# A change to a kernel

A Trainium2 kernel in raw Bass. Each change is traced through the code before it is run; then its result is given, and at the end why.

## The inputs

From the reference program:

~~~python
D_MODEL = 1024
BATCH = 1
SEQ = 1024
DEPTH = 2
GRID_W = 64
CTX_LEN = 256
W_CONV = D_MODEL
W_LRU = D_MODEL
W_EVEN = W_CONV + W_LRU
N_LRU_HEADS = 8
LRU_HEAD_DIM = W_LRU // N_LRU_HEADS
CONV_WIDTH = 31
CONV_PAD = (15, 15)
SHORT_CONV_WIDTH = 4
SHORT_CONV_PAD = (2, 1)
LRU_C = 8.0
W_POOL = 2 * D_MODEL
POOL_WINDOWS = (2, 4, 8, 16)
N_POOL_GROUPS = len(POOL_WINDOWS)
POOL_GROUP_DIM = W_POOL // N_POOL_GROUPS
N_EVEN = (DEPTH + 1) // 2
N_ODD = DEPTH // 2
RMS_EPS = 1e-6
LN_EPS = 1e-5
PLE_DIM = 256
N_MIXERS = 2
EPS = 1e-6
GLA_HEADS = 4
GLA_KEY_DIM = D_MODEL // 2
GLA_VAL_DIM = D_MODEL
GLA_DK = GLA_KEY_DIM // GLA_HEADS
GLA_DV = GLA_VAL_DIM // GLA_HEADS
GLA_GATE_RANK = 16
GLA_GATE_NORMALIZER = 16.0
GLA_CHUNK = 64
GLA_IN = 2 * GLA_KEY_DIM + 2 * GLA_VAL_DIM + GLA_GATE_RANK
FOX_HEADS = 16
FOX_WIDTH = D_MODEL
FOX_HD = FOX_WIDTH // FOX_HEADS
FOX_BLOCK = 128
FOX_IN = 4 * FOX_WIDTH + FOX_HEADS
N_GLA = (DEPTH + 1) // 2
N_FOX = DEPTH // 2
def setup_inputs(seed=0):
    out = dict(first_inputs(seed))
    for name, value in second_inputs(seed + 1).items():
        if name != "x":
            out[name + "_2"] = value
    return out
def setup_inputs(seed=0):
    import zlib
    import numpy as np
    out = dict(_drawn_inputs(seed))
    spreads = {}
    factors = {'ev_conv_b': 8.0,
     'ev_ln_g': 5.155,
     'ev_ln_b': 8.0,
     'ev_b_r': 8.0,
     'ev_b_i': 8.0,
     'od_scale': 2.907,
     'norm_mixer_2': 2.912,
     'gla_o_norm_2': 5.949,
     'fox_q_norm_2': 8.0,
     'fox_k_norm_2': 8.0,
     'ple_norm_2': 8.0,
     'final_norm_2': 2.715}
    for name, (base, spread) in spreads.items():
        noise = np.random.default_rng([zlib.crc32(name.encode()), seed]).standard_normal(out[name].shape)
        drawn = base * np.exp(spread * noise) if base else spread * noise
        out[name] = __import__('jax').numpy.asarray(drawn.astype(out[name].dtype))
    for name, factor in factors.items():
        out[name] = (out[name] * factor).astype(out[name].dtype)
    return out
~~~

## The kernel

This version passes the check below. Parts that the changes do not touch are left out, as marked.

~~~python
import numpy as np
import concourse.bass as bass
from concourse import mybir
F32, F32R, BF16 = mybir.dt.float32, mybir.dt.float32r, mybir.dt.bfloat16
ALU, ACT, AX = mybir.AluOpType, mybir.ActivationFunctionType, mybir.AxisListType
P = 128
D = 1024
T = 1024
C = 256
KT = D // P
TC = T + C
HALF = 512
# ... lines 13 to 54 left out
class Line:
# ... lines 56 to 66 left out
    def repeat(self, times, steps, body):
        start = self.base + self.k
        with self.eng.Fori(0, times) as i:
            self.base, self.k = start + i * steps, 0
            body(i)
            assert self.k == steps, (self.k, steps)
        self.base, self.k = start + times * steps, 0
def build(nc, dram, out):
# ... lines 75 to 80 left out
    def S(name):
        if name not in sems:
            sems[name] = nc.alloc_semaphore(name)
        return sems[name]
# ... lines 85 to 147 left out
    ps = nc.alloc_psum_tensor("ps", [P, 8, HALF], F32)
# ... lines 149 to 153 left out
    def bank(b, lo=0, hi=HALF):
# ... lines 155 to 250 left out
    STEPS_AT = {}
    for j, halves in enumerate((range(0, 5), range(5, 10), range(11, 18), range(18, 24))):
        STEPS_AT |= {h: (j, ks) for h, ks in spread(list(range(8)), list(halves)).items()}
    STEPS_AT |= {5: (1, [0, 1]), 6: (1, [2]), 7: (1, [3, 4]), 8: (1, [5]), 9: (1, [6, 7])}
    STEPS_LAST = {h: x for h, x in STEPS_AT.items() if h < 11}
    STEPS_LAST |= {h: (2, ks) for h, ks in spread(list(range(8)), list(range(11, 22))).items()}
# ... lines 257 to 274 left out
    def low_part(p, i, hh):
        if isinstance(p, int) and p == 7:
# ... lines 277 to 306 left out
    def _(sp):
# ... lines 308 to 329 left out
        def at_least(sem, v):
            if not isinstance(v, int) or v > 0:
                sp.wait_ge(S(sem), v)
                sp.sem_inc(S("begun"), 1)
# ... lines 334 to 351 left out
        def load_tile(name, i, j, at, w, widths, before=0):
            sp.wait_ge(S("w_split"), first[name] + before + j + i * len(widths) + 1)
            if name == "w_fox_in":
                sp.sem_inc(S("begun"), 1)
# ... lines 356 to 358 left out
        def fox_pair(i, widths):
            for j, w in enumerate(widths):
                if j == 3 and not (isinstance(i, int) and i == 0):
# ... lines 362 to 364 left out
            if isinstance(i, int) and i == 0:
# ... lines 366 to 369 left out
            if not (isinstance(i, int) and i == 0):
# ... lines 371 to 418 left out
    def _(pool):
# ... lines 420 to 427 left out
        def split_tile(name, i, j, w, widths, before):
            n = first[name] + before + j + i * len(widths)
            b = wbuf(name, j)
            if name == "w_gla_in" and j == 4:
                pool.wait_ge(S("g_att"), i + 1)
                for q in range(2):
                    pool.sem_inc(S("begun"), 1)
# ... lines 435 to 442 left out
            pool.sem_inc(S("begun"), 1)
# ... lines 444 to 498 left out
    def _(pe):
# ... lines 500 to 509 left out
        def project(s, dst, hi, lo, kts=8, off=0, kt0=0, ready=None, chunks=None, start=True, stop=True,
                    ks=None):
            for k in ks or range(kts):
# ... lines 513 to 515 left out
                for c0, cn, o in chunks or [(0, HALF, dst[:, 0:HALF]), (HALF, HALF, dst[:, HALF:2 * HALF])]:
                    src = o[1:] if isinstance(o, tuple) else (hi, lo)
                    o = o[0] if isinstance(o, tuple) else o
# ... lines 519 to 569 left out
        def two_tiles(name, after, tiles, evacuated, takes):
            steps = [(0, q, k) for q in range(2) for k in range(KT)]
            for k in range(KT + 4):
                steps += [(1, 0, k)] if k < KT else []
                steps += [(1, 1, k - 4)] if k >= 4 else []
            for c, q, k in steps:
# ... lines 576 to 761 left out
                        pe.wait_ge(S(ring), 2 * i + q + 1)
                    take(nm, i, j)
                    project(j % 2, slot(q), hi, lo, ready=ready if q == 0 else None, start=(p_ == 0),
                            stop=(p_ == len(parts) - 1)).then_inc(S("w_used"), 1)
                    j += 1
        def y_ready(part, k):
            pe.wait_ge(S("o_gs"), 8 * part + 2 + k + 1)
        def odd_groups(part):
            nm = "w_odd_in_" + "ab"[part]
            def group(i, chase=False):
                g = 2 * part + i
                act = lambda n: pe.wait_ge(S("o_act"), 8 * g + n)
                yev = lambda n: pe.wait_ge(S("o_y"), 4 * g + n)
                if chase:
                    act(7)
                    yev(3)
                    two_tiles("eout", nm, [(0, 0), (1, 2)], lambda c: half_added("eout", 12 + c),
                              [lambda: take(nm, i, 0), lambda: take(nm, i, 1)])
                for j in range(2 if chase else 0, 4):
                    (act, yev)[j % 2](7 + j // 2 if j % 2 == 0 else 3 + j // 2)
                    take(nm, i, j)
                    project(j % 2, slot(j), h_hi, h_lo).then_inc(S("w_used"), 1)
                for n, (kind, j) in enumerate(ODD_ORDER):
                    take(nm, i, 4 + n)
                    if kind == 0:
                        act((9, 11, 13, 14)[j])
                        project(n % 2, slot(2 * j % 4), h_hi, h_lo).then_inc(S("w_used"), 1)
                    else:
                        act(10) if j == 0 else act(12) if j == 1 else yev(3 + j)
                        if j == 0:
                            pe.wait_ge(S("o_d"), 4 * g + 4)
                        project(n % 2, slot((2 * j + 1) % 4), d_hi, d_lo, kts=4).then_inc(S("w_used"), 1)
            if part == 0:
                group(0, chase=True)
                group(1)
            else:
                with pe.Fori(0, 2) as i:
                    group(i)
            pe.wait_ge(S("w_used"), first["w_odd_out_" + "ab"[part]] + 2)
            end(pe)
        def out_phase(part, nm, after):
            out_pair(nm, 0, [(y_hi, y_lo, lambda k: y_ready(part, k))], "x_added", 2)
            with pe.Fori(0, 3) as i:
                out_pair(nm, i + 1, [(y_hi, y_lo, None)], "x_added", 2)
            pe.wait_ge(S("w_used"), first[after] + 2)
            end(pe)
        odd_groups(0)
        pe.wait_ge(S("o_y"), 4 * 1 + 7)
        out_phase(0, "w_odd_out_a", "w_odd_in_b")
        pe.wait_ge(S("x_added"), 2 + KT)
        odd_groups(1)
        pe.wait_ge(S("o_y"), 4 * 3 + 7)
        out_by_halves("oout_b", "w_odd_out_b", lambda c: (lambda k: y_ready(1, k)) if c == 0 else None, (y_hi, y_lo))
        def gla_free(c):
            half_added("oout_b", 12 + c)
        two_tiles("oout_b", "w_gla_rank", [(wbuf("w_gla_rank", 0), 4), (wbuf("w_gla_in", 0), 0)], gla_free,
                  [lambda: take("w_gla_rank", 0, 0), lambda: take("w_gla_in", 0, 0)])
        def gla_values(i):
            def part(blk, ks):
                o = bank(4 + blk // 2, blk % 2 * DV, (blk % 2 + 1) * DV)
                for k in ks:
                    c = slice(k % 4 * DV, (k % 4 + 1) * DV)
                    b = wbuf("w_gla_in", 2 + k // 4)
                    w1, w2 = wh[b][:, c], wl[b][:, c]
                    x1 = h_hi[:, k * T + blk * P:k * T + (blk + 1) * P]
                    x2 = h_lo[:, k * T + blk * P:k * T + (blk + 1) * P]
                    pe.matmul(o, x1, w1, start=(k == 0), stop=False)
                    pe.matmul(o, x1, w2, start=False, stop=False)
                    last = pe.matmul(o, x2, w1, start=False, stop=(k == KT - 1))
                return last
            take("w_gla_in", i, 2)
            for blk in range(0, 8, 2):
                part(blk, range(4))
            take("w_gla_in", i, 3)
            for blk in range(0, 8, 2):
                part(blk, range(4, 8))
            for blk in range(1, 8, 2):
                last = part(blk, range(8))
            return last
        def gla_head(i, begun=False):
# ... lines 842 to 848 stand in the diff
                                     alr[0:16, b * HALF:(b + 1) * HALF], start=True, stop=True)
                last.then_inc(S("g_lg"), 1)
            gates()
            for j in range(1 if begun else 0, 2):
                if begun:
                    half_added("oout_b", 15)
                take(nm, i, j)
                project(wbuf(nm, j), slot(j), h_hi, h_lo).then_inc(S("w_used"), 1)
            pe.wait_ge(S("g_ab"), i + 1)
            gla_values(i).then_inc(S("w_used"), 2)
            pe.wait_ge(S("g_kdec"), i + 1)
            for b in range(8):
                last = pe.matmul(slot(0)[:, b * P:(b + 1) * P], kin[:, b * P:(b + 1) * P],
                                 qin[:, b * P:(b + 1) * P], start=True, stop=True)
            last.then_inc(S("g_pe"), 1)
            for b in range(8):
                last = pe.transpose(slot(1)[:, b * P:(b + 1) * P], kdec[:, b * P:(b + 1) * P], ident)
            last.then_inc(S("g_pe"), 1)
            pe.wait_ge(S("g_kdt"), i + 1)
            for r in range(4):
                if r >= 2:
                    pe.wait_ge(S("g_st"), 16 * i + 4 * (r - 1) + 1)
                for c in range(4):
                    n = 4 * r + c
                    lo = 64 * (n % 2)
                    last = pe.matmul(kv_at(n), kdt[lo:lo + 64, (n // 2) * P:(n // 2 + 1) * P],
                                     vt[lo:lo + 64, (n // 2) * DV:(n // 2 + 1) * DV], start=True, stop=True)
                last.then_inc(S("g_kv"), 1)
                if r == 0:
                    pe.wait_ge(S("g_kdt"), i + 1)
                if r == 1:
                    pe.wait_ge(S("g_causal"), 2 * i + 2)
                if r in (1, 3):
                    for b in range(4 * (r // 2), 4 * (r // 2) + 4):
                        pe.wait_ge(S("g_st"), 16 * i + 2 * b + 2)
                        for v in range(2):
                            o = slot(v)[:, b * P:(b + 1) * P]
                            pe.matmul(o, vt[:, b * DV + v * P:b * DV + (v + 1) * P], att[:, b * P:(b + 1) * P],
                                      start=True, stop=False)
                            for c in range(2):
                                n = 2 * b + c
                                if n == 0:
                                    continue
                                last = pe.matmul(slot(v)[:, b * P + c * 64:b * P + c * 64 + 64],
                                                 st[:, (n % 8) * DV + v * P:(n % 8) * DV + (v + 1) * P],
                                                 qin[:, b * P + c * 64:b * P + c * 64 + 64], start=False, stop=(c == 1))
                        last.then_inc(S("g_o"), 1)
            pe.wait_ge(S("g_st"), 16 * i + 16)
            take(nm, i, 4)
            project(wbuf(nm, 4), slot(2), h_hi, h_lo).then_inc(S("w_used"), 1)
            pe.wait_ge(S("g_sq"), i + 1)
            for b in range(2):
                for v in range(2):
                    last = pe.matmul(bank(6 + b), ones, osq[:, v * T + b * HALF:v * T + (b + 1) * HALF],
                                     start=(v == 0), stop=(v == 1))
            last.then_inc(S("g_ss"), 1)
            take(nm, i, 5)
            pe.wait_ge(S("g_g0"), i + 1)
            project(wbuf(nm, 5), slot(2), h_hi, h_lo).then_inc(S("w_used"), 1)
        gla_head(0, begun=True)
        with pe.Fori(0, 3) as i:
            gla_head(i + 1)
        pe.wait_ge(S("w_used"), first["w_gla_out"] + 2)
        end(pe)
        pe.wait_ge(S("g_go"), 5)
        out_by_halves("gout", "w_gla_out", lambda c: (lambda k: pe.wait_ge(S("g_y"), k + 1)) if c == 0 else None,
                      (y_hi, y_lo))
        def ple(r, before):
            nm, name = f"w_ple_{r}", f"ple{r}"
            after = "w_fox_gate" if r == 0 else None
            base = first[nm]
            pe.wait_ge(S("p_split"), r + 1)
            for c in range(2):
                for m in range(8):
                    t = 8 * c + m
                    if t < 3:
                        half_added(before, (13, 15, 15)[t])
                    else:
                        pe.wait_ge(S("p_added"), 16 * r + t - 2)
                    o = bank(2 * (t % 3)), bank(2 * (t % 3) + 1)
# ... lines 929 to 948 left out
        def at_least(sem, v):
            if not isinstance(v, int) or v > 0:
# ... lines 951 to 965 left out
        def project_next(n, h, steps):
            if h not in steps:
                return
            j, ks = steps[h]
            if isinstance(n, int) and n == 0 and j == 0:
                return
            if ks and ks[0] == 0:
                if j == 0:
                    at_least("f_g", n)
                elif j < 3:
                    at_least("f_raw", 3 * n + j)
                else:
                    at_least("f_raw", 3 * n + 3)
                take("w_fox_in", n, j)
            for k in ks:
                last = project(j % 2, slot(3), h_hi, h_lo, ks=(k,))
            if ks and ks[-1] == 7:
                last.then_inc(S("w_used"), 1)
# ... lines 984 to 1001 left out
            B, (c, b, q0, q1) = pair_buf[par], queries(i)
            banks_free("S", p, i, like)
            r = 2 * set_of("S", like, i)
            keys, n = slice(b * P, (b + 1) * P), q1 - q0
            for hh in range(2):
                for x, y in (("kh", "qh"), ("kh", "ql"), ("kl", "qh")):
                    rows = slice(64 * hh, 64 * hh + 64)
                    last = pe.matmul(bank(r + hh, 0, n), B[x][rows, keys], B[y][rows, q0:q1],
                                     start=(x + y == "khqh"), stop=(x == "kl" and b < 4 * c))
            if b >= 4 * c:
                for hh in range(2):
                    last = pe.matmul(bank(r + hh, 0, P), tri[:, :], idb[:, :], start=False, stop=True)
            last.then_inc(S("f_st"), 1)
        def values(p, par, i):
            c, b, q0, q1 = queries(i)
            at_least("f_pl", 24 * p + 2 * i + 2)
            if i == 0:
                at_least("f_vl", p + 1)
            if b == 0:
                at_least("f_ln", 4 * p + 2 * c)
                at_least("f_yg", 4 * p + 2 * c)
            n = q1 - q0
            for hh in range(2):
                o = bank(4 + hh, q0 - c * HALF, q1 - c * HALF)
                x = 2 * (i % 2) + hh
                pe.matmul(o, v_block(0, b, hh), pth[x][:, 0:n], start=(b == 0), stop=False)
                pe.matmul(o, v_block(0, b, hh), low_part(p, i, hh)[:, 0:n], start=False, stop=False)
                last = pe.matmul(o, v_block(1, b, hh), pth[x][:, 0:n], start=False, stop=(b == 4 * c + 3))
            last.then_inc(S("f_pv"), 1)
        def norms(n, par, j, like):
            pe.wait_ge(S("f_sq"), 2 * n + j + 1)
            banks_free("N", n, j, like)
            r = 2 * set_of("N", like, j)
            x = pair_buf[par][("qh_f", "kh_f")[j]]
            for c in range(2):
                last = pe.matmul(bank(r + c), heads, x[:, c * HALF:(c + 1) * HALF], start=True, stop=True)
            last.then_inc(S("f_ss"), 1)
        def turn_values(p, like):
            pe.wait_ge(S("f_raw"), 3 * p + 3)
            banks_free("T", p, 0, like)
            o = slot(set_of("T", like, 0))
            for b in range(8):
                last = pe.transpose(o[:, b * P:(b + 1) * P], v_f[:, b * P:(b + 1) * P], ident)
            last.then_inc(S("f_vt"), 1)
        def early_out(t, ks):
            base = first["w_fox_out"]
            if ks[0] == 0:
                if t == 0:
                    pe.wait_ge(S("f_g"), 8)
                pe.wait_ge(S("w_split"), base + t + 3)
            last = project(wbuf("w_fox_out", t), None, h_hi, h_lo, chunks=[(0, HALF, out_bank("fout", t))], ks=ks,
                           ready=(lambda k: pe.wait_ge(S("yf_ready"), k + 1)) if t == 0 else None)
            if ks[-1] == KT - 1:
                last.then_inc(S("w_used"), 1)
        def window(p, par, like, attend=True, carry=True, project_more=True):
            n, npar = p + 1, 1 - par
            for h in range(24):
                if not attend and h == 10:
                    pe.wait_ge(S("f_c"), 1)
                    for b in range(8):
                        last = pe.transpose(bank(4, 16 * b, 16 * b + 16), fz[2][0:16, b * P:(b + 1) * P],
                                            ident[0:16, 0:16])
                    last.then_inc(S("f_ct"), 1)
                if attend and h % 2 == 0 and (project_more or h == 0):
                    scores(p, par, h // 2, like)
                if attend and h == 0:
                    if carry:
                        values(p - 1, 1 - par, NU - 1)
                    turn_values(p, like)
                if not project_more and h % 2 == 0 and h // 2 + 1 < NU:
                    scores(p, par, h // 2 + 1, like)
                if not project_more and h < KT:
                    if h == 0:
                        at_least("f_raw", 3 * p + 3)
                        take("w_fox_in", p, 3)
                    last = project(1, slot(3), h_hi, h_lo, ks=(h,))
                    if h == KT - 1:
                        last.then_inc(S("w_used"), 1)
                if not project_more and h in EARLY_AT:
                    early_out(*EARLY_AT[h])
# ... lines 1082 to 1093 stand in the diff
            window(2 * i + 1, 1, 1)
            window(2 * i + 2, 0, 2)
        window(5, 1, 1)
        window(6, 0, 2)
        window(7, 1, 7, project_more=False)
        values(7, 1, NU - 1)
        end(pe)
        early_out(1, (6, 7))
        pe.wait_ge(S("f_add"), 24 * 8)
        out_by_halves("fout", "w_fox_out", lambda c: lambda k: pe.wait_ge(S("yf_ready"), 8 * c + k + 1), (h_hi, h_lo),
                      done=2)
        ple(1, "fout")
        pe.wait_ge(S("w_used"), TILES + 2)
        end(pe)
        half_stats("ple1", 1)
        begin(pe, "end")
    @block.scalar
    def _(act):
        line = Line(act, S("act_line"))
        A = act.activation
        def rsqrt(dst, src, n, eps):
            line(A(dst, src, ACT.Ln, bias=eps[:, 0:1], scale=1.0 / n))
            return A(dst, dst, ACT.Exp, scale=-0.5)
        def p_load(layer):
            for k in range(2):
                r = (2 * layer + k) * P
                act.dma_start(pf[:, 2 * k:2 * k + 2, :],
                              dram["pT"][r:r + P, :].rearrange("p (c t) -> p c t", c=2)).then_inc(S("p_loaded"), 16)
        def half_rs(name, c):
            n = 2 * NORM[name] + c
            act.wait_ge(S("half_stats"), n + 1)
            o = half_factor(name, c)
            line(A(o, stat_bank(name, c), ACT.Ln, bias=eps6[:, 0:1], scale=1.0 / D))
            A(o, o, ACT.Exp, scale=-0.5).then_inc(S("half_rs"), 1)
        def squares_of(name, t, skip=()):
            n = 16 * NORM[name] + t
            if name in ADD:
                act.wait_ge(S("r_added"), 16 * ADD[name] + t + 1)
            else:
                act.wait_ge(S("p_added"), 16 * int(name[-1]) + t + 1)
            if t >= 2:
                act.wait_ge(S("half_sq_used"), n - 1)
            A(sq_half(t), xh(*divmod(t, 8)), ACT.Square).then_inc(S("half_sq"), 1)
        def half_rs2(c):
            act.wait_ge(S("rs2_in"), c + 1)
            line(A(th(3), th(3), ACT.Ln, bias=eps6[:, 0:1], scale=1.0 / D))
            A(th(3), th(3), ACT.Exp, scale=-0.5).then_inc(S("rs2"), 1)
        def half_high(name, c, k):
            n = h_base(name, c) + k
            act.wait_ge(S("n_scaled"), n + 1)
            if name == "eout":
                ins = A(hcol(h_hi, c, k), th(4 + k % 2), ACT.Identity, bias=modv[:, 48 + 2 * k:49 + 2 * k])
            else:
                ins = A(hcol(h_hi, c, k), th(4 + k % 2), ACT.Copy)
            ins.then_inc(S("n_high"), 1)
        def load_x(src):
            for c in range(2):
                act.dma_start(xr[:, 8 * c * HALF:8 * (c + 1) * HALF].rearrange("p (k t) -> p k t", k=KT),
                              src.rearrange("(k p) t -> p k t", p=P)[:, :, c * HALF:(c + 1) * HALF])\
                    .then_inc(S(f"x_half{c}"), 16)
        def store_x(c, k0, k1):
            act.dma_start(x_d.rearrange("(k p) t -> p k t", p=P)[:, k0:k1, c * HALF:(c + 1) * HALF],
                          xr[:, (8 * c + k0) * HALF:(8 * c + k1) * HALF].rearrange("p (k t) -> p k t", k=k1 - k0))\
                .then_inc(S("x_stored"), 16)
        act.wait_ge(S("vec_loaded"), 16)
        act.wait_ge(S("consts"), 1)
        A(silp[:, :].rearrange("p (k m) -> p k m", m=32)[:, :, 0:2],
          V("c", 0, 16).rearrange("p (k v) -> p k v", v=2), ACT.Silu).then_inc(S("silc"), 1)
        def mod_row(c):
            act.wait_ge(S("mod_used"), c + 1)
            if c >= 2:
                act.wait_ge(S("mod_turned"), c - 1)
            A(mrow[c % 2][:, :], bank(2 + c % 2) if c < NEARLY else bank(7 - c % 2), ACT.Copy).then_inc(S("mod_row"), 1)
        line(A(lt[0][:, :], V("lam", 0, 16), ACT.Abs))
        A(lt[0][:, :], lt[0][:, :], ACT.Exp, scale=-1.0).then_inc(S("lam_exp"), 1)
        for k in range(KT):
            act.wait_ge(S(("x_loaded", "x_more")[k // 4]), 16)
            if k >= 2:
                act.wait_ge(S("x_sq_used"), k - 1)
            A(squares[:, (k % 2) * T:(k % 2 + 1) * T], col(xr, k), ACT.Square).then_inc(S("x_sq"), 1)
# ... lines 1174 to 1413 left out
        act.wait_ge(S("f1_new"), 8)
# ... lines 1415 to 1422 left out
        for k in (0, 4):
            act.wait_ge(S("f1_new"), 8 + k + 4)
# ... lines 1425 to 1512 left out
        def at_least(sem, v):
            if not isinstance(v, int) or v > 0:
# ... lines 1515 to 1554 left out
        def weigh(p, par, i, like):
# ... lines 1556 to 1561 left out
            for hh in range(2):
                x = 2 * (i % 2) + hh
                act.wait_ge(S("f_exp"), 24 * p + 2 * i + hh + 1)
                if isinstance(p, int) and p == 7 and i > 1:
# ... lines 1566 to 1577 left out
        def window(p, par, like, attend=True, carry=True, project_more=True):
            n, npar = p + 1, 1 - par
            for h in range(24):
                raw_at = (5, 10, 22 if isinstance(n, int) and n == 7 else 18)
# ... lines 1582 to 1643 left out
    def _(dve):
# ... lines 1645 to 1742 left out
        def even_head(i, between):
# ... lines 1744 to 1770 left out
            acc, begun, last = [slot(2), slot(3)], [False, False], 0
            taps = CONV_FIRST if i is None else CONV
            for n, (j, a) in enumerate(taps):
                s, w = upad[:, j:j + T], V("conv_w", 8 * j + h)
                if not begun[a]:
# ... lines 1776 to 1791 left out
                begun[a], last = True, a
# ... lines 1793 to 1953 left out
            v3 = lambda t: t[:, :].rearrange("p (r c) -> p r c", c=80)
            for i in range(2):
                g = 2 * part + i
                w0 = first[nm] + 2 + 12 * i
                if i == 1:
                    dve.wait_ge(S("w_used"), w0)
                for j in range(4):
                    for b in range(2):
                        dve.wait_ge(S("o_u"), 8 * g + 2 * j + b + 1)
                        bufs = [pa, pb]
                        line(TT_(v3(pa)[:, :, 1:80], v3(up)[:, :, 0:79], v3(up)[:, :, 1:80], ALU.add))
                        cur, a, z = 0, 1, 80
                        for e in range(g):
                            s = 1 << e
                            a, z = a + s, z - s
                            line(TT_(v3(bufs[1 - cur])[:, :, a:z], v3(bufs[cur])[:, :, a - s:z - s],
                                     v3(bufs[cur])[:, :, a + s:z + s], ALU.add))
                            cur = 1 - cur
                        p3 = v3(bufs[cur])[:, :, 8:72]
                        rc = V("rcount", 64 * g, 64).unsqueeze(1).to_broadcast((P, 8, 64))
                        line(TT_(p3, p3, rc, ALU.mult))
                        o3 = v3(bufs[1 - cur])[:, :, 8:72]
                        line(TT_(o3, p3, v3(up)[:, :, 8:72], ALU.subtract))
                        dve.sem_inc(S("o_up"), 1)
                        dh = d_hi[:, j * T + b * HALF:j * T + (b + 1) * HALF]
                        dl = d_lo[:, j * T + b * HALF:j * T + (b + 1) * HALF]
                        r3 = lambda t: t.rearrange("p (r c) -> p r c", c=64)
                        line(dve.tensor_copy(r3(dh), o3))
                        line(TT_(r3(dl), o3, r3(dh).bitcast(F32), ALU.subtract))
                    dve.sem_inc(S("o_d"), 1)
                for j in range(4):
                    dve.wait_ge(S("w_used"), w0 + 5 + ODD_ORDER.index((1, j)))
                    dve.wait_ge(S("o_act"), 8 * g + 13 + j)
                    t = gs[j % 2][:, :]
                    m = 4 * i + j
                    STT(out=t, in0=slot((2 * j + 1) % 4), scalar=V("od_scale", 8 * part + m), in1=t,
                        op0=ALU.mult, op1=ALU.mult).then_inc(S("o_y"), 1)
                    dve.wait_ge(S("o_y"), 4 * g + j + 5)
                    line(dve.tensor_copy(col(y_hi, m), t))
                    line(TT_(col(y_lo, m), t, col(y_hi, m).bitcast(F32), ALU.subtract))
                    dve.sem_inc(S("o_gs"), 1)
            end(dve)
        begin(dve, "odd_a")
        dve.sem_inc(S("o_gs"), 2)
        line(dve.memset(up[:, :], 0.0))
        dve.sem_inc(S("o_up"), 1)
        odd_groups(0)
        begin(dve, "oout_a")
        residual(lambda m: mod(1, 0, 2, m), "w_odd_out_a")
        end(dve)
        begin(dve, "odd_b")
        odd_groups(1)
        begin(dve, "oout_b")
        fg2, fgn = lt[0][:, 0:8], lt[1][:, 0:8]
        line(TT_(fg2, V("final_g", 0, 8), V("final_g", 0, 8), ALU.mult))
        line(TT_(fgn, V("final_g", 0, 8), V("norm_mixer", 0, 8), ALU.mult))
        def both_norms(c):
            half_rs("oout_b", c)
            dve.wait_ge(S("scaled_stats"), c + 1)
            line(dve.tensor_copy(th(3), bank(4 + c)))
            line(TT_(th(3), th(3), bank(6 + c), ALU.mult))
            TT_(th(3), th(3), bank(6 + c), ALU.mult).then_inc(S("rs2_in"), 1)
        def both_factors(c):
            dve.wait_ge(S("rs2"), c + 1)
            line(TT_(th(3), th(3), bank(6 + c), ALU.mult))
        def final_x(c, k):
            dve.wait_ge(S("n_scaled"), h_base("oout_b", c) + k + 1)
            STT(out=xh(c, k), in0=xh(c, k), scalar=V("final_g", k), in1=bank(6 + c), op0=ALU.mult, op1=ALU.mult)\
                .then_inc(S("f1_new"), 1)
        for c in range(2):
            for m in range(8):
                half_residual("oout_b", "w_odd_out_b", c, m, lambda m: mod(1, 0, 2, m))
                if c == 1 and m == 0:
                    dve.wait_ge(S("scaled_stats"), 1)
                half_square("oout_b", c, m, bank(4 + c), lambda m: fg2[:, m:m + 1])
                if m == 7:
                    summed()
                if c == 1 and m == 1:
                    both_norms(0)
                if c == 1 and m == 3:
# ... lines 2034 to 2042 stand in the diff
            final_x(1, k)
        dve.wait_ge(S("h_ready"), h_base("oout_b", 2))
        dve.wait_ge(S("f1_new"), 16)
        end(dve)
        begin(dve, "gla")
        dve.sem_inc(S("g_go"), 1)
        line(dve.memset(cmask[:, :], 1.0))
        line(dve.memset(cmask[:, :].rearrange("p (n c) -> p n c", c=CH)[:, :, 0:1], 0.0))
        def gla_head(i):
            wu = lambda n: dve.wait_ge(S("w_used"), first["w_gla_in"] + 2 + n + 6 * i)
            line(dve.memset(att[:, :], 0.0))
            line(dve.memset(st[:, 0:DV], 0.0))
            dve.wait_ge(S("g_lg"), i + 1)
            TS(cum[:, :], slot(3), V("b_a", i), 0.0, ALU.add, ALU.min).then_inc(S("g_min"), 1)
            dve.wait_ge(S("g_te"), i + 1)
            line(TT_(te[:, :], cum[:, :], te[:, :], ALU.subtract))
            dve.tensor_tensor_scan(out=cum[:, :], data0=cmask[:, :], data1=te[:, :], initial=0.0,
                                   op0=ALU.mult, op1=ALU.add).then_inc(S("g_cum"), 1)
            dve.wait_ge(S("g_exp"), 4 * i + 1)
            wu(1)
            line.go(STT(out=qin[:, :], in0=slot(0), scalar=DK ** -0.5, in1=te[:, :], op0=ALU.mult, op1=ALU.mult))
            dve.wait_ge(S("g_exp"), 4 * i + 3)
            wu(2)
            line(TT_(kin[:, :], slot(1), kdec[:, :], ALU.mult))
            c3 = cum[:, :].rearrange("p (n c) -> p n c", c=CH)
            TT_(kdec[:, :].rearrange("p (n c) -> p n c", c=CH), c3[:, :, CH - 1:CH].to_broadcast((P, 16, CH)),
                c3, ALU.subtract).then_inc(S("g_cl"), 1)
            dve.wait_ge(S("g_exp"), 4 * i + 4)
            TT_(kdec[:, :], slot(1), kdec[:, :], ALU.mult).then_inc(S("g_kdec"), 1)
            dve.wait_ge(S("g_pe"), 2 * i + 1)
            for q in range(2):
                r = slice(64 * q, 64 * q + 64)
                line.go(dve.tensor_copy(att[r, :].rearrange("p (b c) -> p b c", b=8)[:, :, 64 * q:64 * q + 64],
                                        slot(0)[r, :].rearrange("p (b c) -> p b c", b=8)[:, :, 64 * q:64 * q + 64]))
            line.sync()
            dve.sem_inc(S("g_att"), 1)
            dve.sem_inc(S("g_st"), 1)
            for n in range(15):
                if n % 4 == 0:
                    dve.wait_ge(S("g_kv"), 4 * i + n // 4 + 1)
                if n + 1 >= 8:
                    if (n + 1) % 2 == 0:
                        dve.wait_ge(S("g_o"), 8 * i + (n + 1 - 8) // 2 + 1)
                STT(out=st[:, ((n + 1) % 8) * DV:((n + 1) % 8 + 1) * DV], in0=st[:, (n % 8) * DV:(n % 8 + 1) * DV],
                    scalar=dec[:, n:n + 1], in1=kv_at(n),
                    op0=ALU.mult, op1=ALU.add).then_inc(S("g_st"), 1)
                dve.wait_ge(S("g_st"), 16 * i + n + 2)
            dve.wait_ge(S("g_rs"), i + 1)
            for v, y in enumerate((kdec, kin)):
                line.go(STT(out=y[:, :], in0=slot(v), scalar=V("o_norm", v), in1=cum[:, :], op0=ALU.mult, op1=ALU.mult))
            line.sync()
            dve.sem_inc(S("g_go"), 1)
            for v, (y, sem) in enumerate(((kdec, "g_g0"), (kin, "g_g1"))):
                dve.wait_ge(S(sem), i + 1)
                line(TT_(y[:, :], y[:, :], (att, kdt)[v][:, :], ALU.mult))
                line(dve.tensor_copy(col(y_hi, 2 * i + v), y[:, :]))
                line(TT_(col(y_lo, 2 * i + v), y[:, :], col(y_hi, 2 * i + v).bitcast(F32), ALU.subtract))
                dve.sem_inc(S("g_y"), 1)
        line.repeat(4, 2 + 1 + 2 + 2 + 8, gla_head)
        end(dve)
        begin(dve, "gout")
        out_by_halves("gout", "w_gla_out", lambda k: V("ple_norm", k), lambda: p_split(0))
        end(dve)
        def ple(r, factor):
            name = f"ple{r}"
            begin(dve, name)
            for t in range(16):
                c, m = divmod(t, 8)
                dve.wait_ge(S("p_sig"), 16 * r + t + 1)
                o = bank(2 * (t % 3))
                line(TT_(o, o, th(2 + t % 2), ALU.mult))
                TT_(xh(c, m), o, xh(c, m), ALU.add).then_inc(S("p_added"), 1)
                dve.wait_ge(S("p_added"), 16 * r + t + 1)
                half_square(name, c, m, xs_half(c))
                if m == 7:
                    summed()
                if c == 1 and m in AT_TILE:
                    if m == min(AT_TILE):
                        half_rs(name, 0)
                    factor(0, AT_TILE[m])
# ... lines 2123 to 2141 left out
        def at_least(sem, v):
            if not isinstance(v, int) or v > 0:
# ... lines 2144 to 2159 left out
        def maxima(n, j, like):
# ... lines 2161 to 2168 left out
            for hh in range(2):
                o = bank(r + hh, 0, (hi - lo) * P)
                at_least("f_max", 24 * n + 2 * j + hh - 1)
                dve.sem_inc(S("begun"), 1)
# ... lines 2173 to 2176 left out
        def add_scores(p, i, like):
# ... lines 2178 to 2181 left out
            if not (isinstance(p, int) and p == 7):
# ... lines 2183 to 2358 left out
~~~

## The check

Each version is built for the chip and then run in the instruction-level simulator with its race detector on. The run must end, and the outputs must be finite and agree with the reference within bounds. A version can fail by a data race, a semaphore race, a deadlock, NaN or inf, wrong values, a read of memory that it has not written, or a refusal by the build. The simulator fills memory that was never written with NaN and refuses most reads of bytes that still belong to an earlier tile.

## Change 1, to the kernel above

~~~diff
--- before.py
+++ after.py
@@ -842,7 +842,10 @@
             nm = "w_gla_in"
             def gates():
                 pe.wait_ge(S("g_alr"), 1)
-                pe.wait_ge(S("g_go"), i + 1)
+                if begun:
+                    pe.wait_ge(S("f1_new"), 16)
+                else:
+                    pe.wait_ge(S("g_go"), i + 1)
                 pe.wait_ge(S("a2_loaded"), 16 * i + 16)
                 for b in range(2):
                     last = pe.matmul(bank(6 + b), a2s[0:16, :],
@@ -1082,12 +1085,16 @@
                 if attend and h % 2 == 1 and h > 1:
                     values(p, par, h // 2 - 1)
                 if project_more:
+                    steps = STEPS_LAST if isinstance(n, int) and n == 7 else STEPS_AT
+                    if h == 11:
+                        project_next(n, h, steps)
                     for kind, j in NEXT_AT.get(h, []):
                         if kind == "N":
                             norms(n, npar, j, like + 1)
                         else:
                             maxima(n, npar, j, like + 1)
-                    project_next(n, h, STEPS_LAST if isinstance(n, int) and n == 7 else STEPS_AT)
+                    if h != 11:
+                        project_next(n, h, steps)
         window(-1, 1, -1, attend=False)
         window(0, 0, 0, carry=False)
         with pe.Fori(0, 2) as i:
@@ -2034,9 +2041,11 @@
                     both_factors(0)
                 if c == 1 and m in AT_BOTH:
                     norm_tiles("oout_b", 0, AT_BOTH[m], lambda k: fgn[:, k:k + 1], th(3))
-        for k in range(KT):
+        for k in range(4):
             final_x(0, k)
         both_norms(1)
+        for k in range(4, KT):
+            final_x(0, k)
         both_factors(1)
         norm_tiles("oout_b", 1, range(KT), lambda k: fgn[:, k:k + 1], th(3))
         for k in range(KT):
~~~

### Trace

1. Hunks in order.
 - PE `gates()`: for `gla_head(0, begun=True)` the wait `g_go >= 1` becomes `f1_new >= 16`; heads 1 to 3 keep `g_go >= i + 1`. The matmuls write banks 6 and 7 and read `a2s` and `alr`.
 - PE `window`: at h = 11 `project_next` runs before the `NEXT_AT` entries instead of after them; `steps` is a new local. It touches `slot(3)` (banks 6, 7), the `w_fox_in` buffers, `f_raw`, `w_used`, and the banks of `norms`/`maxima`.
 - DVE, oout_b: `final_x(0, 0..3)`, then `both_norms(1)`, then `final_x(0, 4..7)`, then `both_factors(1)`. It touches `xh(0,k)`, banks 5, 6, 7, `th(3)`, `f1_new`, `rs2_in`, `rs2`, `half_rs`, `scaled_stats`.

2. Hunk 1, the count of `f1_new`. The printed increments are those of `final_x`: 8 for c = 0 and 8 for c = 1, so 16 is reached only by `final_x(1, 7)`. All are DVE instructions on one queue, and the Trainium skill's PSUM page calls the VectorE queue strict FIFO. No other increment of this name is printed. The ACT waits at 8, 12 and 16 are thresholds on the same rising count, so a fourth waiter makes nothing ambiguous.

3. Hunk 1, banks 6 and 7. Which accesses must be finished before the gate matmuls? `final_x(c, k)` reads `bank(6 + c)`; the last is the one that brings `f1_new` to 16. `both_norms` and `both_factors` read `bank(6 + c)` earlier on DVE. If the ACT `half_rs` output sits there, DVE has already waited for it in `both_norms`. `norm_tiles` for this phase is passed `th(3)` as its factor. `f1_new >= 16` therefore covers the bank readers printed for oout_b.

4. Hunk 1, what else did `g_go >= 1` carry? Before that increment DVE waits `h_ready` at `h_base("oout_b", 2)` and `f1_new` 16, then passes `end` and `begin`. The gate operands have their own waits, `g_alr >= 1` and `a2_loaded >= 16`. `g_alr` presumably follows the rank projection; its ACT line is left out.
 After the gates PE projects tile 1 of `w_gla_in` into `slot(1)` (banks 2, 3), reading all of `h_hi` and `h_lo`. Does that lose the `h_ready` ordering? `two_tiles` on PE has already projected tile 0 of `w_gla_in` over c = 0 and c = 1 and all eight k, thus reading the same h columns earlier on the same engine. Its readiness lines are left out, but they protect that earlier read of the same bytes. Bank reuse is guarded by `half_added("oout_b", 15)`, still in place.

5. Hunk 1, later steps of head 0. Could DVE's gla work now meet PE too early? DVE reads `slot(3)` only after `g_lg >= i + 1`, itself after its own `begin(dve, "gla")`. PE's next large writes, `gla_values` into banks 4 to 7, wait `g_ab >= 1`. The first three chunks of that function cannot overwrite the gates before that wait. The remaining `g_go` counts are unchanged: DVE increments once at the phase start and once per head, so head i + 1 still meets i + 2, and `g_go >= 5` is met after head 3. No cycle arises: DVE reaches `f1_new` 16 without needing `g_lg`.

6. Hunk 2, what happens at h = 11. In `STEPS_AT` the third range is 11..17, in `STEPS_LAST` 11..21; both begin tile j = 2 with `ks[0] == 0` at h = 11. So PE waits `f_raw >= 3n + 2`, calls `take("w_fox_in", n, 2)` and projects into `slot(3)`. For n = 0 that is `f_raw >= 2`, for n = 3 it is 11, for n = 7 it is 23.
 The early return for n = 0 concerns j = 0 only. Tile j = 1 ends at h = 9 with ks 6, 7, and h = 10 carries no projection.

7. Hunk 2, deadlock. Does `f_raw = 3n + 2` depend on a `norms` or `maxima` that now follows? ACT's list is `raw_at = (5, 10, ...)`, so the second raw is issued at ACT's h = 10, and it evacuates the j = 1 projection that PE finished at h = 9. The norms now moved behind stand at h = 11 on PE. `norms` waits `f_sq`, a product of raw data, which points the same way as the projection's wait. The tile's `w_split` needs the buffer of j = 0 free, and j = 0 ended at h = 4. `NEXT_AT` and ACT's and Pool's remaining order are left out, so a dependence through them is unseen; none shows in the printed lines.

8. Hunk 2, banks. Could a norm use `slot(3)`? In the old order a norm at h = 11 was issued just before a projection into banks 6, 7 whose only data waits were `f_raw` and `take`, with no wait for the norm's reader. A norm in set 3 would then have been overwritten unread, so its set must be another one. Swapping two writes to different banks on one PE queue leaves accumulation groups apart: `has_written` clearing acts per bank. `w_used` is incremented only after ks 7, at h = 17 or 20, so its order is unaffected. `steps` is assigned before both uses, and every h other than 11 keeps its old order.

9. Hunk 3, operands. `both_norms(1)` writes `th(3)` and reads banks 5 and 7. `final_x(0, 4..7)` touches `xh(0,k)`, `final_g` and bank 6. Nothing is shared, and ACT's `half_rs2(1)` works in place on `th(3)` only, beside the four `final_x`. `both_factors(1)` still waits `rs2 >= 2` before touching `th(3)`, so the overlap is clean.

10. Hunk 3, the old contents of `th(3)`. The former order waited `n_scaled` through `h_base + 8` before `both_norms(1)`; now only through + 4. Can a c = 0 norm tile still be reading `th(3)` when the `tensor_copy` overwrites it? Those tiles come from `norm_tiles` calls on DVE, all issued in the c = 1 loop, ahead of this copy. If the scaling is DVE's own, the pair is a write-after-read on one engine, and a wait that orders it would lie in left-out lines. The body of `norm_tiles` is left out, so whether another engine reads `th(3)` there is unseen.

11. Hunk 3, progress. DVE now enters `both_norms(1)` with `f1_new` at 4, where it used to be 8. `both_norms(1)` needs `half_rs` from ACT and `scaled_stats >= 2` from PE. ACT has `act.wait_ge(S("f1_new"), 8)` in its stream. If `half_rs("oout_b", 1)` stood behind that line, ACT and DVE would wait on each other. If only `half_rs2(1)` stands behind it, DVE still reaches 8, because the four remaining `final_x` precede `both_factors(1)`. The place of the `half_rs` call lies in left-out lines, so no cycle can be established. PE's `scaled_stats` is not seen to wait on `f1_new`.

12. Hunk 3, bookkeeping. The same eight `final_x(0, ...)` run once each in rising k, so `f1_new = 8` still means all of c = 0 is written, as the ACT wait needs. The `line` calls keep their number, and they lie outside `line.repeat`.

13. Weighing. No printed line yields a fault. The riskiest new access is the gate matmul into banks 6 and 7, closed by `f1_new >= 16`, whose last increment belongs to the last reader. The residual risks are ACT's hidden position of `half_rs` against `f1_new >= 8` (a hang) and the weakened `n_scaled` wait before `th(3)` is rewritten (a race). The forecast is that the version should pass.

Verdict before the run: it passes the check (chance of passing: 75 in 100).

### Result

The version passed the check. It also gave the right result on a Trainium2 chip.

## Why change 1 passed

A near version failed with a data race:

~~~text
PsumBankConflict: PSUM bank conflict (core 0): PE WRITE(ps) and the earlier DVE READ(ps) both use PSUM bank 7, partitions 0-31, and nothing orders them: the earlier instruction is DVE instruction #998 and engine PE is only synchronized with DVE instructions through #990.
[cut]
~~~

From that version to this one:

~~~diff
--- before.py
+++ after.py
@@ -843,5 +843,7 @@
             def gates():
                 pe.wait_ge(S("g_alr"), 1)
-                if not begun:
+                if begun:
+                    pe.wait_ge(S("f1_new"), 16)
+                else:
                     pe.wait_ge(S("g_go"), i + 1)
                 pe.wait_ge(S("a2_loaded"), 16 * i + 16)
@@ -2040,7 +2042,9 @@
                 if c == 1 and m in AT_BOTH:
                     norm_tiles("oout_b", 0, AT_BOTH[m], lambda k: fgn[:, k:k + 1], th(3))
-        for k in range(KT):
+        for k in range(4):
             final_x(0, k)
         both_norms(1)
+        for k in range(4, KT):
+            final_x(0, k)
         both_factors(1)
         norm_tiles("oout_b", 1, range(KT), lambda k: fgn[:, k:k + 1], th(3))
~~~

The place most likely to break is the gate matmul of `gla_head(0, begun=True)`, which writes `bank(6 + b)`, so banks 6 and 7. DVE still reads bank 7 in `final_x(1, k)`, through `in1=bank(6 + c)`. What orders the two is `pe.wait_ge(S("f1_new"), 16)`: each `final_x` adds one on completion, eight for c = 0 and eight for c = 1, so 16 needs every one of those reads to be done.

The near version had only `if not begun:` before the `g_go` wait, so head 0 took no DVE wait there beyond what `g_alr` brought. Its run reported a PE write and an earlier DVE read on bank 7, with PE synchronized only through DVE #990 and the reader at #998. The reader is likely the last `final_x(1, k)`; the message does not name its line. The rule, two engines on one bank and quadrant must be ordered, is in the message and in the Trainium skill's PSUM page.

The move of `both_norms(1)` shares no printed operand with `final_x(0, 4..7)`: bank 6 and `xh` against `th(3)` and banks 5 and 7.

The trace in hindsight. The forecast was right. Steps 2 and 3 decided it: 8 + 8 = 16, and the sixteenth increment belongs to the last printed reader of bank 7.

Step 5 words two things wrongly, though its conclusion holds. It says "The first three chunks of that function cannot overwrite the gates before that wait"; `gla_values` names no chunks, and all of its matmuls, not only a first part, come after `pe.wait_ge(S("g_ab"), i + 1)`. It also calls `gla_values` PE's next large writes, but the `project` of tile 1 into `slot(1)` comes before them, as step 4 says. The "fourth waiter" of step 2 leaves out DVE's own `dve.wait_ge(S("f1_new"), 16)`.

Steps 4, 6, 7, 10 and 11 leaned on left-out lines: the `g_alr` producer, the body of `spread` (which decides whether `STEPS_LAST` starts tile 2 at h = 11), `NEXT_AT`, `norm_tiles` and the place of ACT's `half_rs`. The pass settles the feared cycle of step 11 and the `th(3)` race of step 10 for the simulator; the chip run gave the right result, which does not by itself prove order.

To carry over. When a wait before a matmul into reused PSUM banks is replaced by an earlier one, find the last access to those banks on each other engine and check that the waits which remain can be met only after that access has completed.
